# Two-layer transformer trunk with linear, windowed and memory attention and MLPs

A Trainium2 kernel in Tile, and a series of changes to it. Each change is traced through the code, then its result is given.

The kernel builds one list, `items`, of weight blocks and input pieces, and a single Python loop walks it: DMA loads, `prep` and `split` are traced several items ahead, and `mm` is traced when the item's turn comes. `split` turns F32 data into a high and a low F32R part, and TensorE accumulates high-high, high-low and low-high products in PSUM banks of the tags `main` and `aux`, four slots each. Generator tasks (attention heads, norms, hidden activations) and the closures in `later` are stepped between the matmuls, with ScalarE doing table functions and copies and VectorE the arithmetic. `seven` runs a seven-product block scheme for the output and down projections and adds its sums to the residual tiles `x[t][g]`. Semaphores follow from the recorded accesses, and each tag's slots pass from one tile to the next when the earlier tile's last access is done.

## The inputs

The reference program's inputs, by name, type and shape:

~~~text
x: float32 [1, 256, 2048]
mem: float32 [1, 256, 2048]
mem_norm_g: float32 [2048]
attn_norm_g: float32 [2, 2048]
w_in_gla: float32 [1, 2048, 5648]
w_gate_up: float32 [1, 16, 1024]
b_gate: float32 [1, 1024]
gla_out_norm_g: float32 [1, 384]
w_in_swa: float32 [1, 2048, 2432]
sinks: float32 [1, 24]
w_mem_kv: float32 [2, 2048, 1024]
w_out: float32 [2, 2048, 2048]
mlp_norm_g: float32 [2, 2048]
w_up: float32 [2, 2048, 8192]
w_down: float32 [2, 8192, 2048]
final_norm_g: float32 [2048]
~~~

## The kernel

This version passes the check below. Parts that the changes do not touch are left out, as marked.

~~~python
from contextlib import ExitStack
import numpy as np
import concourse.bass as bass
import concourse.tile as tile
from concourse import mybir
from concourse.masks import make_identity
from concourse._compat import with_exitstack
F32 = mybir.dt.float32
F32R = mybir.dt.float32r
AF = mybir.ActivationFunctionType
ALU = mybir.AluOpType
AX = mybir.AxisListType.X
P = 128
T = 256
D = 2048
NK = 16
EPS = 1e-5
XSCALE = 128.0 ** -0.5
WR = 8
LOAD_AHEAD = 13
PREP_AHEAD = 7
SPLIT_AHEAD = 5
SLOTS = 6
MEM_AT = (10, 15)
WARM = 11
HALVED = 5
GLA_ORDER = []
# ... lines 28 to 36 left out
SWA_COLS = [1536, 1664, 1792] + [1920 + 128 * j for j in range(4)] + [128 * j for j in range(12)]
OUT_ROWS = [[0, 1, 2, 3, 4, 5, 6, 7, 8, 12, 13, 14, 15, 9, 10, 11],
            [12, 13, 14, 15, 0, 1, 2, 3, 4, 5, 6, 7, 8, 9, 10, 11]]
A21, A11, A22, A12, S3, GG, S2, S4 = range(8)
FAST = [(A11, "B11", 0, True, [(0, 0, 1)]),
        (GG, "T1", 1, True, [(1, 1, -1)]),
        (S2, "T2", 0, False, [(0, 1, -1)]),
        (S4, "B22", 1, False, [(0, 1, -1)]),
        (S3, "T3", 0, False, [(1, 1, -1)]),
        (A12, "B21", 1, True, [(0, 0, 1)]),
        (A22, "T4", 0, False, [(1, 0, 1)])]
WOVEN = [4, 4, 3, 2, 2, 1, 0]
WOVEN_FIRST = [6, 4, 2, 2, 1, 1, 0]
WOVEN_MEM = [3, 3, 2, 2, 2, 1, 0]
FAST_OUT = [0, 1, 3, 2, 4, 5, 6]
WOVEN_OUT = [2, 2, 1, 1, 1, 1, 0]
CHUNKS = [0, 1, 2, 3, 8, 9, 10, 11, 4, 5, 6, 7, 12, 13, 14, 15]
CHUNKS_UP = [0, 1, 2, 3, 4, 5, 6, 7, 12, 13, 14, 15, 8, 9, 10, 11]
TURNED = 8
class Item:
    def __init__(self, src, width, split=None, mm=None, into=None, tile=None, prep=None, then=None,
                 load=None):
        self.src, self.width, self.split, self.mm = src, width, split, mm
        self.into, self.tile, self.prep, self.then, self.load = into, tile, prep, then, load
@with_exitstack
def trunk_kernel(ctx: ExitStack, tc: tile.TileContext, a, out):
    nc = tc.nc
    pe, act, dve, pool_e = nc.tensor, nc.scalar, nc.vector, nc.gpsimd
    small = ctx.enter_context(tc.tile_pool(name="small", bufs=1))
    cp = ctx.enter_context(tc.tile_pool(name="cp", bufs=1))
    sp = ctx.enter_context(tc.tile_pool(name="sp", bufs=1))
    wp = ctx.enter_context(tc.tile_pool(name="wp", bufs=4))
    tp = ctx.enter_context(tc.tile_pool(name="tp", bufs=3))
    ps = ctx.enter_context(tc.tile_pool(name="ps", bufs=4, space=bass.MemoryType.PSUM))
    def bank(tag, name):
        return ps.tile([P, 512], F32, tag=tag, name=name)
    act.preload_act_table_set("natural_log_exp_and_others")
    def vec(name, shape, queue):
        t = small.tile(shape, F32, name=name + "_sb")
        queue.dma_start(t, a[name])
        return t
    gains = vec("gains", [P, 5, NK], act)
    G_MEM, G_ATT, G_MLP = 0, 1, 3
    o_gain = vec("o_gain", [P, 3], pool_e)
    sinks = vec("sinks", [P, 24], pool_e)
    ones = cp.tile([P, P], F32, name="ones")
    dve.memset(ones, 1.0)
    glr_tok = small.tile([P, 2, 24], F32, name="glr_tok")
    shift = small.tile([P, 1], F32, name="shift")
    dve.memset(shift, float(-22.5 * np.log(2.0)))
    ident = cp.tile([P, P], F32, name="ident")
# ... lines 88 to 91 left out
    def split_slot(which, name):
        pool = sp if which == "A" else S["phase"].pool
        return [pool.tile([P, 2 * T], F32R, tag=f"{which}{c}", name=f"{name}{c}") for c in range(NK)]
    def split_scaled(dst, src, g):
        act.activation(dst[:, 0:T], src, AF.Copy, scale=g)
        dve.scalar_tensor_tensor(dst[:, T:2 * T], src, g, dst[:, 0:T].bitcast(F32), ALU.mult, ALU.subtract)
    def split_plain(dst, src):
        act.activation(dst[:, 0:T], src, AF.Copy)
        dve.tensor_tensor(dst[:, T:2 * T], src, dst[:, 0:T].bitcast(F32), ALU.subtract)
    class Stats:
        def __init__(self, name):
            self.name = name
            self.ss = small.tile([P, 2, 4], F32, tag="st_ss", name=name + "_ss", bufs=2)
        def add(self, t, g, src):
            junk = tp.tile([P, 512], F32, tag="junk", name=self.name + "_sq", bufs=1)
            act.activation(junk, src, AF.Square, accum_out=self.ss[:, t, g:g + 1])
        def finish(self, t=slice(0, 2)):
            n = self.name
            v = small.tile([P, 2], F32, tag="st_v", name=n + "_v", bufs=2)[:, t]
            dve.tensor_reduce(v, self.ss[:, t, :], AX, ALU.add)
            self.tok = inv_sqrt(n, v, 1.0 / D)
            return self.tok
        def spread(self):
            r = S["phase"].pool.tile([P, T], F32, tag="rs", name=self.name + "_rs",
                                bufs=1 if self.name == "ax1" else 2)
            dve.tensor_copy(r, spread(self.tok, self.name))
            return r
    def spread(tok, name):
        b = bank("aux", name + "_ps")
        for t in range(2):
            w = tp.tile([P, P], F32, tag="st_w", name=f"{name}_w{t}", bufs=2)
# ... lines 123 to 125 left out
    def inv_sqrt(name, src, scale, r=None, v=None, w=None):
        if r is None:
            k = src.shape[1]
            r = small.tile([P, 2], F32, tag="is_r", name=name + "_r", bufs=4)[:, 0:k]
            v = small.tile([P, 2], F32, tag="is_v", name=name + "_v", bufs=2)[:, 0:k]
            w = small.tile([P, 2], F32, tag="is_w", name=name + "_w", bufs=2)[:, 0:k]
        dve.tensor_scalar(v, src, scale, EPS, ALU.mult, ALU.add)
        act.activation(w, v, AF.Ln, scale=2.0 ** -45)
        act.activation(r, w, AF.Exp, scale=-0.5, bias=shift[:, 0:1])
        dve.scalar_tensor_tensor(w, v, -0.5, r, ALU.mult, ALU.mult)
        dve.tensor_tensor(w, w, r, ALU.mult)
        dve.scalar_tensor_tensor(r, w, 1.5, r, ALU.add, ALU.mult)
        return r
    tasks = []
    def fm_halves(name, srcs, rhs, done, order=None, tag="main"):
        order = order or list(range(NK))
        st = {}
        def half(i):
            def mm(wh, wl):
                if i == 0:
                    st["acc"] = bank(tag, name + "_acc")
                acc = st["acc"]
                r = rhs()
                for k in range(8):
                    kk = 8 * i + k
                    rk = r[order[kk]]
                    pe.matmul(acc, wh[:, k * P:(k + 1) * P], rk, start=kk == 0, stop=False, skip_group_check=True)
                    pe.matmul(acc[:, T:2 * T], wl[:, k * P:(k + 1) * P], rk[:, 0:T], start=False, stop=kk == NK - 1,
                              skip_group_check=True)
                if i == 1:
                    done(acc)
            return Item(srcs[i], 1024, mm=mm)
        return [half(0), half(1)]
    def tm_halves(name, srcs, n, lhs, done, order=None, tag="main"):
        order = order or list(range(NK))
        st = {}
        def half(i):
            def mm(wh, wl):
                if i == 0:
                    st["acc"] = [bank(tag, f"{name}_acc{t}") for t in range(2)]
                r = lhs()
                for t in range(2):
                    for k in range(2):
                        rk = r[order[2 * i + k]]
                        h, l = wh[:, k * n:(k + 1) * n], wl[:, k * n:(k + 1) * n]
                        first, last = 2 * i + k == 0, 2 * i + k == NK - 1
                        acc = st["acc"][t][:, 0:n]
                        hi, lo = rk[:, t * P:(t + 1) * P], rk[:, T + t * P:T + (t + 1) * P]
                        pe.matmul(acc, hi, h, start=first, stop=False)
                        pe.matmul(acc, hi, l, start=False, stop=False)
                        pe.matmul(acc, lo, h, start=False, stop=last)
                if i == 7:
                    done(st["acc"])
            return Item(srcs[i], 2 * n, mm=mm)
        return [half(i) for i in range(8)]
    def combine(acc, name):
        u = S["phase"].pool.tile([P, T], F32, tag="u", name=name + "_u", bufs=2)
        act.activation(u, acc[:, T:2 * T], AF.Copy)
        t = S["phase"].pool.tile([P, T], F32, tag="t", bufs=4, name=name + "_t")
        dve.tensor_tensor(t, acc[:, 0:T], u, ALU.add)
        return t
    S = {}
    def put_out(c, src):
        S["os"][c] = S["phase"].pool.tile([P, 2 * T], F32R, tag=f"B{c}", name=f"os{c}")
        split_plain(S["os"][c], src)
    class Phase:
        def __init__(self, name):
            self.cm = tc.tile_pool(name=name, bufs=1)
            self.pool = self.cm.__enter__()
# ... lines 195 to 197 left out
    dp = ctx.enter_context(tc.tile_pool(name="dp", bufs=1, space=bass.MemoryType.DRAM))
    kept = [dp.tile([P, 1024], F32, name=f"kept_{n}") for n in ("mk", "mv")]
    kept_ms = [dp.tile([P, 8 * T], F32, name=f"kept_ms{i}") for i in range(4)]
    def new_mkv(layer):
        pool = S["phase"].pool
        mkv[layer] = [pool.tile([P, 4, T], F32, tag="mk", name=f"mk{layer}"),
                      pool.tile([P, 2, 512], F32, tag="mv", name=f"mv{layer}")]
    def flat(layer, i):
        return mkv[layer][i].rearrange("p a b -> p (a b)")
    def fetch_mkv():
        new_mkv(1)
        act.dma_start(flat(1, 1), kept[1])
        k = S["phase"].pool.tile([P, 4, 384], F32, tag="wpt", name="mk1_tok", bufs=1).rearrange("p a b -> p (a b)")
# ... lines 211 to 213 left out
        for h in (0, 2):
# ... lines 215 to 219 left out
            act.activation(mkv[1][0][:, h:h + 2, :].rearrange("p h m -> p (h m)"), b, AF.Copy)
    def act_item(src, first, n, key, gain, start=None):
        def split(raw):
            if start:
                start()
            for j in range(n):
                c = first + j
                split_scaled(S[key][c], raw[:, j * T:(j + 1) * T], gains[:, gain, c:c + 1])
        return Item(src, n * T, split=split)
    def mem_items():
        def item(i):
            def start():
                if i == 0:
                    S["ms"] = split_slot("B", "ms")
            it = act_item(a["mem"][:, 4 * T * i:4 * T * (i + 1)], 4 * i, 4, "ms", G_MEM, start)
            scale_split = it.split
            def split(raw):
                scale_split(raw)
                for j in range(4):
                    pool_e.dma_start(kept_ms[i][:, 2 * T * j:2 * T * (j + 1)], S["ms"][4 * i + j].bitcast(F32))
            it.split = split
            return it
        return [item(i) for i in range(4)]
    def mem_stat_items():
        def item(t, i):
            def split(raw):
                if t == i == 0:
                    S["mem_st"] = Stats("mem")
                for j in range(2):
                    S["mem_st"].add(t, 2 * i + j, raw[:, j * 512:(j + 1) * 512])
                if t == i == 1:
                    S["mem_st"].finish()
            return Item(a["mem_tok"][t, :, i * 1024:(i + 1) * 1024], 1024, split=split)
        return [item(t, i) for t in range(2) for i in range(2)]
    def x_tok_items():
        def item(t, g):
            def into():
                x[t][g] = cp.tile([P, 512], F32, name=f"x{t}{g}")
                return x[t][g]
            def split(raw):
                if t == g == 0:
                    S["st"] = Stats("ax0")
                S["st"].add(t, g, raw)
                if (t, g) == (1, 3):
                    S["st"].finish()
            return Item(a["x_tok"][t, :, g * 512:(g + 1) * 512], 512, split=split, into=into, tile=lambda: x[t][g])
        return [item(t, g) for t in range(2) for g in range(4)]
    def mem_halves():
# ... lines 268 to 280 left out
    def mem_later():
        ms = [None] * NK
        def done(i):
            def f(accs):
                w = S["phase"].pool.tile([P, 2, 512], F32, tag="relu", name=f"kept{i}", bufs=1)
                for t in range(2):
                    act.activation(w[:, t, :], accs[t], AF.Copy, scale=S["mem_st"].tok[:, t:t + 1])
                act.dma_start(kept[i], w.rearrange("p t n -> p (t n)"))
            return f
        def fetch(i):
            def load():
                for j in range(4):
                    c = 4 * i + j
                    ms[c] = sp.tile([P, 2 * T], F32R, tag=f"A{c}", name=f"ms1{c}")
# ... lines 295 to 300 left out
    def xattn_task(layer, h, xq):
# ... lines 302 to 309 left out
        nd = small.tile([P, 2, 2], F32, tag="xnd", name="xnd", bufs=2)
# ... lines 311 to 313 left out
        if layer == 0:
            p = pool.tile([P, 512], F32, tag="gl_e", name="xp").rearrange("p (t m) -> p t m", t=2)
        else:
            p = pool.tile([P, 2, T], F32, tag="xp", name="xp", bufs=1)
        for t in range(2):
            act.activation(p[:, t, :], s3[:, t, :], AF.Exp, bias=nm[:, t:t + 1], scale=XSCALE, accum_out=d[:, t:t + 1])
        dve.reciprocal(d, d)
        for t in range(2):
            dve.tensor_scalar(p[:, t, :], p[:, t, :], d[:, t:t + 1], None, ALU.mult)
        yield
        yield
        yield
        b = bank("aux", f"xt{layer}{h}")
        for m in range(2):
            for t in range(2):
                pe.transpose(b[:, m * T + t * P:m * T + (t + 1) * P], p[:, t, m * P:(m + 1) * P], ident)
        if layer == 0:
            pt = pool.tile([P, 2, 2, P], F32, tag="gl_cs", name="xpt").rearrange("p m t i -> p m (t i)")
        else:
            pt = pool.tile([P, 2, T], F32, tag="xpt", name="xpt", bufs=1)
# ... lines 334 to 340 left out
    def gla_halves():
        hs = []
        def v_done(g):
            def f(accs):
                if g == 0:
                    S["v"] = [S["phase"].pool.tile([P, 2, 512], F32, tag=f"v{i}", name=f"v{i}") for i in range(3)]
                for t in range(2):
                    w = min(388, 1536 - g * 388)
                    for i in range(3):
                        lo, hi = max(g * 388, i * 512), min(g * 388 + w, i * 512 + 512)
                        if lo < hi:
                            act.activation(S["v"][i][:, t, lo - i * 512:hi - i * 512],
                                           accs[t][:, lo - g * 388:hi - g * 388], AF.Copy,
                                           scale=S["st"].tok[:, t:t + 1])
                    if w < 388:
                        act.activation(glr_tok[:, t, 0:16], accs[t][:, w:388], AF.Copy, scale=S["st"].tok[:, t:t + 1])
                if g == 3:
                    tasks.append(gate_task())
# ... lines 359 to 378 left out
        def proj_done(job, idx):
            kind, h, j = job
            def f(acc):
                pool = S["phase"].pool
                if idx == 0:
                    S["r"] = S["st"].spread()
                    S["os"] = {}
                t = combine(acc, f"p{idx}")
                if kind == "k":
                    if j == 0:
                        S["kT", h] = pool.tile([P, 2, T], F32, tag="kT", name=f"kT{h}", bufs=2)
                    dve.tensor_tensor(S["kT", h][:, j, :], t, S["r"], ALU.mult)
                elif kind == "q":
                    if j == 0:
                        S["qT", h] = pool.tile([P, 2, T], F32, tag="qT", name=f"qT{h}", bufs=2)
                    dve.scalar_tensor_tensor(S["qT", h][:, j, :], t, 1.0 / 16, S["r"], ALU.mult, ALU.mult)
                    if j == 1:
                        tasks.append(gla_task(h))
                elif kind == "g":
                    sg = S["phase"].pool.tile([P, T], F32, tag="t", bufs=4, name=f"sg{idx}")
                    dve.tensor_tensor(t, t, S["r"], ALU.mult)
                    act.activation(sg, t, AF.Abs)
                    act.activation(sg, sg, AF.Exp, scale=-1.0)
                    act.activation(sg, sg, AF.Ln, bias=1.0)
                    dve.scalar_tensor_tensor(sg, t, 0.0, sg, ALU.min, ALU.subtract)
                    act.activation(sg, sg, AF.Exp)
                    dve.tensor_tensor(sg, t, sg, ALU.mult)
                    dve.scalar_tensor_tensor(sg, S["on", h][:, j, :], o_gain[:, j:j + 1], sg, ALU.mult, ALU.mult)
                    put_out(3 * h + j, sg)
                else:
                    xq = pool.tile([P, 2, T], F32, tag="kT", name=f"xq0{h}", bufs=2)[:, 0, :]
                    dve.tensor_tensor(xq, t, S["r"], ALU.mult)
                    tasks.append(xattn_task(0, h, xq))
# ... lines 412 to 420 left out
    def gate_task():
# ... lines 422 to 424 left out
        glr = pool.tile([P, T], F32, name="glr")
        dve.memset(glr, 1.0)
        S["wg"] = pool.tile([P, T], F32, name="wg")
# ... lines 428 to 433 left out
    def gla_task(h):
        pool = S["phase"].pool
        def tmp(name, shape, bufs=1):
            return pool.tile(shape, F32, tag=name, name=f"{name}{h}", bufs=bufs)
# ... lines 438 to 451 left out
        xb = small.tile([P, 2], F32, tag="gl_xb", name=f"gl_xb{h}", bufs=1)
        dve.tensor_tensor(xb, cs[:, :, 0, 127], cs[:, :, 0, 63], ALU.subtract)
        dve.tensor_scalar(xb, xb, 1.0 / 16, None, ALU.mult)
        ex = S["phase"].pool.tile([P, 2, P], F32, tag="t", bufs=4, name=f"ex{h}")
# ... lines 456 to 486 left out
        for j in range(3):
# ... lines 488 to 493 left out
            sq.append(S["phase"].pool.tile([P, T], F32, tag="sq", name=f"gsq{h}{j}", bufs=2))
# ... lines 495 to 502 left out
        inv_sqrt(f"go{h}", b[:, 0:T], 1.0 / 384, r, *[S["phase"].pool.tile([P, T], F32, tag="t", bufs=4, name=f"go{h}_{z}") for z in "vw"])
# ... lines 504 to 507 left out
    def start_swa():
        pool = S["phase"].pool
        dist = pool.tile([P, 384], F32, name="dist")
# ... lines 511 to 519 left out
        S["kd"] = [pool.tile([P, T], F32, name=f"kd{g}") for g in range(3)]
        S["vt"] = pool.tile([P, 2, 256], F32, name="vt")
        S["os"] = {}
        tasks.append(fetch_mkv())
    def kv_task(c, t):
# ... lines 525 to 536 left out
        for _ in range(3):
            yield
        b = bank("aux", f"vt{c}")
        for i in range(2):
            pe.transpose(b[:, i * P:(i + 1) * P], t[:, i * P:(i + 1) * P], ident)
        dve.tensor_copy(S["vt"][:, :, (c - 1) * P:c * P], b.rearrange("p (i f) -> p i f", i=4)[:, 0:2, :])
    def swa_task(c, qs):
        pool = S["phase"].pool
        yield
        yield
        g = c // 4
        kd, dist = S["kd"][g], S["dist"]
        st = small.tile([P, 3, 4, 2], F32, tag="wst", name="wst", bufs=2)
        nm, d, es = st[:, 0], st[:, 1], st[:, 2]
        pp = pool.tile([P, 4, 384], F32, tag="wp", name="wp", bufs=2)
        bs = [bank("aux", f"ws{2 * c + i}") for i in range(4)]
        for j in range(2):
            for cols, keys in ((slice(0, P), slice(0, P)), (slice(P, 384), slice(0, T))):
                for i in (2 * j, 2 * j + 1):
                    r = slice(64 * (i % 2), 64 * (i % 2) + 64)
                    qc = slice(0, P) if cols.start == 0 else slice(P, T)
                    pe.matmul(bs[i][:, cols], qs[j][r, qc], kd[r, keys], start=True, stop=True)
        for i in range(4):
            slope = float(np.exp2(np.float32(-8.0 * (2 * c + i + 1) / 24)))
            dve.scalar_tensor_tensor(pp[:, i, :], dist, -slope, bs[i][:, 0:384], ALU.mult, ALU.add)
        yield
        dve.tensor_reduce(nm[:, :, 0], pp[:, :, 0:P], AX, ALU.max)
        dve.tensor_reduce(nm[:, :, 1], pp[:, :, P:384], AX, ALU.max)
        sk = sinks[:, 2 * c:2 * c + 4].unsqueeze(2).to_broadcast([P, 4, 2])
        dve.tensor_tensor(nm, nm, sk, ALU.max)
        dve.tensor_tensor(es, sk, nm, ALU.subtract)
        dve.tensor_scalar(nm, nm, -1.0, None, ALU.mult)
        act.activation(es, es, AF.Exp)
        for i in range(4):
            for t, cols in ((0, slice(0, P)), (1, slice(P, 384))):
                act.activation(pp[:, i, cols], pp[:, i, cols], AF.Exp, bias=nm[:, i, t:t + 1],
                               accum_out=d[:, i, t:t + 1])
        yield
        dve.tensor_tensor(d, d, es, ALU.add)
        dve.reciprocal(d, d)
        for i in range(4):
            for t, cols in ((0, slice(0, P)), (1, slice(P, 384))):
                dve.tensor_scalar(pp[:, i, cols], pp[:, i, cols], d[:, i, t:t + 1], None, ALU.mult)
        yield
        yield
        pt = pool.tile([P, 4, 384], F32, tag="wpt", name="wpt", bufs=1)
        for i in range(4):
            b = bank("aux", f"wt{c}{i}")
            for j in range(3):
                pe.transpose(b[:, j * P:(j + 1) * P], pp[:, i, j * P:(j + 1) * P], ident)
            act.activation(pt[:, i, :], b[:, 0:384], AF.Copy)
        yield
        yield
        vt = S["vt"][:, :, 64 * (g + 1):64 * (g + 2)]
        bs = [bank("aux", f"wo{c + j}") for j in range(2)]
        for j in range(2):
            for z in range(2):
# ... lines 594 to 602 left out
    def swa_halves():
        hs = []
        def done(idx):
            def f(acc):
                if idx == 0:
                    S["phase"].close()
                    S["phase"] = Phase("swa")
                pool = S["phase"].pool
                if idx == 0:
                    S["st"].finish()
                    S["r"] = S["st"].spread()
                    start_swa()
                t = combine(acc, f"s{idx}")
                if idx < 3:
                    kv = pool.tile([P, T], F32, tag="kv", name=f"kv{idx}", bufs=3)
                    dve.tensor_tensor(kv, t, S["r"], ALU.mult)
                    tasks.append(kv_task(idx, kv))
                elif idx < 7:
                    q = pool.tile([P, T], F32, tag="xq", name=f"xq1{idx}", bufs=3)
                    dve.tensor_tensor(q, t, S["r"], ALU.mult)
                    tasks.append(xattn_task(1, idx - 3, q))
                else:
                    q = pool.tile([P, T], F32, tag="q", name=f"q{idx}", bufs=4)
                    dve.scalar_tensor_tensor(q, t, 0.125, S["r"], ALU.mult, ALU.mult)
                    S["q", idx] = q
                    if idx % 2 == 0:
                        tasks.append(swa_task(idx - 8, [S["q", idx - 1], q]))
            return f
        jobs = [fm_halves(f"s{idx}", [a["w_swa"][idx, i] for i in range(2)], lambda: S["xs"], done(idx), CHUNKS)
                for idx in range(len(SWA_COLS))]
        return late_start(jobs)
# ... lines 634 to 647 left out
    def norm_split(g, name, gain):
        for j in range(0, 4, 2):
# ... lines 650 to 653 left out
            for i in range(2):
                c = 4 * g + j + i
                S["xs"][c] = sp.tile([P, 2 * T], F32R, tag=f"A{c}", name=f"{name}{c}")
# ... lines 657 to 670 left out
    def seven(label, pairs, order, sums, block, mult, room, ended):
        held = {}
        def item(idx, u, pair):
            o, name, which, first, uses = FAST[idx]
            def mm(wh, wl):
                if u == 0 and pair not in sums:
                    sums[pair] = {}
                if u == 0 and which not in sums[pair]:
                    sums[pair][which] = bank("main", f"{label}{pair}{which}")
                acc = sums[pair][which]
                mult(acc, u, o, wh, wl, first and u == 0, u == 1)
                if u == 1:
                    def take():
                        for t, col, sign in uses:
                            dst = x[t][2 * pair + col]
                            if sign > 0:
                                dve.tensor_tensor(dst, acc, dst, ALU.add)
                            else:
                                dve.tensor_tensor(dst, dst, acc, ALU.subtract)
                            ended(name, pair, col)
                    later.append([1, take])
            def tile_of(kind):
                return lambda *_: held[kind, pair, u]
            def new(kind):
                def f():
                    held[kind, pair, u] = room(kind, pair, u)
                    return held[kind, pair, u]
                return f
            def plus(other):
                return lambda raw: pool_e.dma_start(held["sum", pair, u], block(pair, u, other), accum_op=ALU.add)
            def first_sum():
                dve.tensor_tensor(held["sum", pair, u], held["sum", pair, u], held["b12", pair, u], ALU.add)
            def third_sum(raw):
                dve.tensor_tensor(held["b12", pair, u], held["b12", pair, u], raw, ALU.add)
            if name == "B11":
                return Item(block(pair, u, "B11"), 1024, mm=mm, into=new("sum"), tile=tile_of("sum"))
            if name == "T1":
                return Item(block(pair, u, "B12"), 1024, mm=mm, into=new("b12"), tile=tile_of("sum"),
                            prep=first_sum, then=plus("B22"))
            if name == "T2":
                return Item(None, 1024, mm=mm, tile=tile_of("sum"), then=plus("B21"))
            if name == "T4":
                return Item(None, 1024, mm=mm, tile=tile_of("sum"))
            if name == "T3":
                return Item(None, 1024, mm=mm, tile=tile_of("b12"))
            if name == "B22":
                return Item(block(pair, u, "B22"), 1024, mm=mm, then=third_sum)
            return Item(block(pair, u, name), 1024, mm=mm)
        return [item(idx, u, pair) for idx in order for u in range(2) for pair in pairs]
# ... lines 720 to 728 left out
    def out_halves(layer):
        rows = OUT_ROWS[layer]
        wo = a["w_out"]
        def out_group(g, parts, ended):
            st = {}
            def part(i):
                def mm(wh, wl):
                    if i == parts[0]:
                        st["acc"] = [bank("main", f"o{layer}{g}_acc{t}") for t in range(2)]
                        if (g, i) == (0, 0):
                            tasks.append(operands_task())
                    for t in range(2):
                        for k in range(2):
                            rk = S["os"][rows[2 * i + k]]
                            h, l = wh[:, k * 512:(k + 1) * 512], wl[:, k * 512:(k + 1) * 512]
                            acc = st["acc"][t]
                            first, last = (i, k) == (parts[0], 0), (i, k) == (parts[-1], 1)
                            hi, lo = rk[:, t * P:(t + 1) * P], rk[:, T + t * P:T + (t + 1) * P]
                            pe.matmul(acc, hi, h, start=first, stop=False)
                            pe.matmul(acc, hi, l, start=False, stop=False)
                            pe.matmul(acc, lo, h, start=False, stop=last)
                    if i == parts[-1]:
                        add_residual(g, st["acc"])
                        ended(g)
                return Item(wo[layer, g, i], 1024, mm=mm)
            return [part(i) for i in parts]
        left = {}
        def scratch(tag):
            pool = S["phase"].pool
            if tag == "mk":
                return pool.tile([P, 4, T], F32, tag="mk", name="o_sum0").rearrange("p a b -> p (a b)")
            if tag == "mv" or layer == 0:
                return pool.tile([P, 2, 512], F32, tag=tag, name=f"o_{tag}").rearrange("p a b -> p (a b)")
            t = pool.tile([P, 4, 384], F32, tag=tag, name=f"o_{tag}", bufs=2 if tag == "wp" else 1)
            return t.rearrange("p a b -> p (a b)")[:, 0:1024]
        def operands_task():
            for _ in range(3):
                yield
            for u in range(2):
# ... lines 768 to 781 left out
                for i, o in enumerate((S3, GG, S2, S4)):
                    c = 8 + 4 * u + i
                    left[u, o] = sp.tile([P, 2 * T], F32R, tag=f"A{c}", name=f"o{layer}left{u}{i}")
# ... lines 785 to 788 left out
                yield
        def mult(acc, u, o, wh, wl, first, last):
            for c in range(2):
                if (u, o) in left:
                    r, k = left[u, o], c * P
                else:
                    half, t = {A11: (0, 0), A12: (1, 0), A22: (1, 1)}[o]
                    r, k = S["os"][rows[4 * u + 2 * half + c]], t * P
                hi, lo = r[:, k:k + P], r[:, T + k:T + k + P]
                h, l = wh[:, c * 512:(c + 1) * 512], wl[:, c * 512:(c + 1) * 512]
                pe.matmul(acc, hi, h, start=first and c == 0, stop=False, skip_group_check=True)
                pe.matmul(acc, hi, l, start=False, stop=False, skip_group_check=True)
                pe.matmul(acc, lo, h, start=False, stop=last and c == 1, skip_group_check=True)
        def block(pair, u, name):
            return wo[layer, 2 * pair + int(name[2]) - 1, 2 * u + int(name[1]) - 1]
        def room(kind, pair, u):
            if kind == "sum":
                return scratch(("mk", "mv")[u])
            return scratch(("v2", "v0")[u] if layer == 0 else "wp")
        def normed(g):
            tasks.append(norm_task(g, f"mx{layer}", G_MLP + layer))
        def ended(name, pair, col):
            if name in ("T3", "T4"):
                normed(2 * pair + col)
# ... lines 813 to 816 left out
    def mlp_halves(layer):
# ... lines 818 to 820 left out
        FULL = 8 if layer == 0 else 7
# ... lines 822 to 824 left out
        def up(n):
            st = {}
            def part(i):
                def mm(wh, wl):
                    if i == 0:
                        st["acc"] = [bank("aux", f"u{layer}{n}_acc{t}") for t in range(2)]
                    for t in range(2):
                        for k in range(2):
                            rk = S["xs"][CHUNKS_UP[2 * i + k]]
                            h, l = wh[:, k * 512:(k + 1) * 512], wl[:, k * 512:(k + 1) * 512]
                            hi, lo = rk[:, t * P:(t + 1) * P], rk[:, T + t * P:T + (t + 1) * P]
                            acc = st["acc"][t]
                            pe.matmul(acc, hi, h, start=i == k == 0, stop=False)
                            pe.matmul(acc, hi, l, start=False, stop=False)
                            pe.matmul(acc, lo, h, start=False, stop=2 * i + k == NK - 1)
                    if i == 7:
                        p = S["phase"].pool.tile([P, 2, 512], F32, tag="relu", name=f"p{layer}{n}", bufs=1)
                        for t in range(2):
                            act.activation(p[:, t, :], st["acc"][t], AF.Relu, scale=S["st"].tok[:, t:t + 1])
                        making[n] = hid_task(n, p)
                        tasks.append(making[n])
                return Item(a["w_up"][layer, n - TURNED, i], 1024, mm=mm)
            return [part(i) for i in range(8)]
        def up_turned(n):
            st = {}
            def done(j):
                def f(acc):
                    if n == j == 0:
                        S["st"].finish()
                        S["room"] = S["phase"].pool.tile([P, 4, T], F32, tag="relu", name=f"room{layer}", bufs=1)
                        dve.tensor_copy(S["room"][:, 0, :], spread(S["st"].tok, S["st"].name))
                    if j == 0:
                        st["q"] = S["phase"].pool.tile([P, 8, T], F32, tag="sq", name=f"q{layer}{n}", bufs=1)
                    r, w = S["room"][:, 0, :], S["room"][:, 1 + j % 2, :]
                    act.activation(w, acc[:, T:2 * T], AF.Copy)
                    def rest():
                        dve.tensor_tensor(w, acc[:, 0:T], w, ALU.add)
                        dve.scalar_tensor_tensor(w, w, 0.0, r, ALU.max, ALU.mult)
                        for i, o in enumerate((A11, A21) if j < 2 else (A12, A22)):
                            act.activation(st["q"][:, o, (j % 2) * P:(j % 2 + 1) * P], w[:, i * P:(i + 1) * P],
                                           AF.Square)
                        if j == 3:
                            making[n] = hid_operands(n, st["q"])
                            tasks.append(making[n])
                    if n < 2:
                        rest()
                    else:
                        later.append([0, rest])
                return f
            jobs = [fm_halves(f"u{layer}{n}{j}", [a["w_up_turned"][layer, 4 * n + j, i] for i in range(2)],
                              lambda: S["xs"], done(j), CHUNKS_UP, "main" if n < 2 else "aux") for j in range(4)]
            if n == 0:
                mm = jobs[0][0].mm
                def begin(wh, wl):
                    open_phase()
                    mm(wh, wl)
                jobs[0][0].mm = begin
                return [z[0] for z in jobs] + [z[1] for z in jobs]
            return [z for job in jobs for z in job]
        def hid_task(n, p):
# ... lines 885 to 887 left out
            q = pool.tile([P, 8, T], F32, tag="sq", name=f"q{layer}{n}", bufs=1)
# ... lines 889 to 899 left out
        def hid_operands(n, q):
            u = S["phase"].pool.tile([P, 7, 512], F32R, tag="hid", name=f"hid{layer}{n}", bufs=3)
# ... lines 902 to 916 left out
        def operand(n, o, c):
# ... lines 918 to 923 left out
            return u[:, o, c * P:(c + 1) * P], u[:, o, T + c * P:T + (c + 1) * P]
        def products(acc, n, o, wh, wl, first, last):
            for c in range(2):
                hi, lo = operand(n, o, c)
# ... lines 928 to 932 left out
        def down_fast(e):
            def block(pair, u, name):
                return wd[layer, e, 2 * pair + int(name[2]) - 1, 2 * u + int(name[1]) - 1]
            def mult(acc, u, o, wh, wl, first, last):
                products(acc, 2 * e + u, o, wh, wl, first, last)
            def room(kind, pair, u):
                return S["phase"].pool.tile([P, 1024], F32, tag=f"{kind}{pair}{u}", name=f"{kind}{layer}{e}{pair}{u}")
            def ended(name, pair, col):
                if e == 7 and name in ("T3", "T4"):
                    tasks.append(norm_end_task(2 * pair + col))
            return seven(f"d{layer}{e}", range(2), range(7), sums, block, mult, room, ended)
        LAST = [(14 + i // 2, (A11, A21) if i % 2 == 0 else (A12, A22)) for i in range(4)]
        def down_plain(g):
            st = {}
            def part(i):
                def mm(wh, wl):
                    if i == 0:
                        if g == 0:
                            S["gfin"] = []
                            for z in range(2):
                                f = S["phase"].pool.tile([P, 1024], F32, tag=f"sum0{z}", name=f"gfin{z}")
                                act.dma_start(f, a["g_fin"][:, z * 1024:(z + 1) * 1024])
                                S["gfin"] += [f[:, 0:512], f[:, 512:1024]]
                        st["acc"] = [bank("main", f"d{layer}7{g}_acc{t}") for t in range(2)]
                    for t in range(2):
                        n, o = LAST[i]
                        products(st["acc"][t], n, o[t], wh, wl, i == 0, i == 3)
                    if i == 3:
                        add_residual(g, st["acc"])
                        finish(g)
                return Item(wd[layer, 7, g, i], 1024, mm=mm)
            return [part(i) for i in range(4)]
        def finish(g):
            if g == 0:
                S["st"] = Stats("fin")
            for t in range(2):
                S["st"].add(t, g, x[t][g])
                dve.tensor_tensor(x[t][g], x[t][g], S["gfin"][g], ALU.mult)
        def last_group(hs, at):
            f = [None] * 4
            acc = {}
            def fetch(i):
                def split(raw):
                    f[i] = [[sp.tile([P, 512], F32R, tag=f"A{4 * i + 2 * z + k}", name=f"f{i}{z}{k}") for k in range(2)]
                            for z in range(2)]
                    for k in range(2):
                        r = raw[:, k * 512:(k + 1) * 512]
                        act.activation(f[i][0][k], r, AF.Copy)
                        dve.tensor_tensor(f[i][1][k], r, f[i][0][k].bitcast(F32), ALU.subtract)
                return Item(wd[layer, 7, 3, i], 1024, split=split)
            def part(t, i, cols, last):
                def mm(wh, wl):
                    if i == 0:
                        acc[t] = bank("main", f"last_acc{t}{cols.start}")
                        if cols.start == 0:
                            fin_begin(t)
                    n, o = LAST[i]
                    for c in range(2):
                        hi, lo = operand(n, o[t], c)
                        h, l = f[i][0][c][:, cols], f[i][1][c][:, cols]
                        z = acc[t][:, cols]
                        pe.matmul(z, hi, h, start=i == 0 and c == 0, stop=False, skip_group_check=True)
                        pe.matmul(z, hi, l, start=False, stop=False, skip_group_check=True)
                        pe.matmul(z, lo, h, start=False, stop=i == 3 and c == 1, skip_group_check=True)
                    if i == 3:
                        fin_part(t, acc[t], cols, last)
                return Item(None, 0, mm=mm)
# ... lines 1000 to 1005 left out
        def fin_begin(t):
            fin[t] = small.tile([P, 8], F32, tag="fin", name=f"fin{t}", bufs=2)
            pre = fin[t][:, 0:1]
            dve.tensor_reduce(pre, S["st"].ss[:, t, 0:3], AX, ALU.add)
            dve.tensor_scalar(pre, pre, 1.0 / D, EPS, ALU.mult, ALU.add)
        def fin_part(t, acc, cols, last):
            pre, ss, v, b, w, c, r0, r = [fin[t][:, i:i + 1] for i in range(8)]
            xl = x[t][3][:, cols]
            dve.tensor_tensor(xl, acc[:, cols], xl, ALU.add)
            junk = tp.tile([P, 512], F32, tag="junk", name=f"fin_sq{t}", bufs=1)
            if last:
                dve.tensor_scalar(b, pre, 2.0 ** -45, None, ALU.mult)
            act.activation(junk[:, cols], xl, AF.Square, accum_out=ss)
            dve.tensor_scalar(v if last else pre, ss, 1.0 / D, pre, ALU.mult, ALU.add)
            if last:
                act.activation(w, ss, AF.Ln, scale=2.0 ** -45 / D, bias=b)
                act.activation(r0, w, AF.Exp, scale=-0.5, bias=shift[:, 0:1])
            dve.tensor_tensor(xl, xl, S["gfin"][3][:, cols], ALU.mult)
            if last:
                dve.scalar_tensor_tensor(c, r0, v, r0, ALU.mult, ALU.mult)
                dve.tensor_scalar(c, c, -0.5, 1.5, ALU.mult, ALU.add)
# ... lines 1027 to 1041 left out
        for g in range(4):
            if g == 3:
                last_group(hs, len(hs) - 8)
            else:
                hs += down_plain(g)
        return hs
    S["phase"] = Phase("gla")
    S["xs"] = split_slot("A", "ax0")
    x = [[None] * 4, [None] * 4]
    items = gla_halves() + out_halves(0) + mlp_halves(0) + swa_halves() + out_halves(1) + mlp_halves(1)
    n = len(items)
    raw, hi, lo = {}, {}, {}
    later = []
    def load(i):
        h = items[i]
        if h.load:
            h.load()
# ... lines 1059 to 1063 left out
        raw[i] = wp.tile([P, 1024], F32, tag="wr", name="wr", bufs=WR)
        nc.sync.dma_start(raw[i][:, 0:h.width], h.src)
    def prep(i):
        if items[i].prep:
            items[i].prep()
    def split(i):
# ... lines 1070 to 1073 left out
        r = h.tile() if h.tile else raw.pop(i)
# ... lines 1075 to 1077 left out
        hi[i] = wp.tile([P, 1024], F32R, tag="wh", name="wh", bufs=SLOTS)
        lo[i] = wp.tile([P, 1024], F32R, tag="wl", name="wl", bufs=SLOTS)
# ... lines 1080 to 1101 left out
    for i in range(n):
# ... lines 1103 to 1108 left out
        if items[i].mm:
            step_later()
            step_tasks()
            items[i].mm(hi.pop(i, None), lo.pop(i, None))
    S["phase"].close()
def _prepare(inputs):
    f = {k: np.asarray(v) for k, v in inputs.items()}
    def chunks(v):
        return np.ascontiguousarray(np.moveaxis(v.reshape(v.shape[:-1] + (NK, P)), -1, 0))
    def tokens(v):
        return np.ascontiguousarray(v[0].T.reshape(NK, P, T).transpose(1, 0, 2)).reshape(P, NK * T)
    def fm(w, cols=None, rows=None):
        w = w.reshape(NK, P, w.shape[1])
        if rows is not None:
# ... lines 1123 to 1127 left out
        return np.ascontiguousarray(w).reshape(len(w), 2, P, 1024)
    def tm(w, n, rows=None):
        f = w.shape[1]
        if rows is not None:
# ... lines 1132 to 1158 left out
def _build(a):
# ... lines 1160 to 1162 left out
    for name, v in a.items():
        arrays[f"in_{name}_dram"] = v
        aps[name] = nc.dram_tensor(f"in_{name}_dram", v.shape, F32, kind="ExternalInput").ap()
    out = nc.dram_tensor("out_0_dram", (2, P, D), F32, kind="ExternalOutput").ap()
# ... lines 1167 to 1176 left out
~~~

## The check

Each version is built for the chip and then run in the instruction-level simulator with its race detector on. The run must end, and the outputs must be finite and agree with the reference within bounds. A version can fail by a data race (a PSUM bank conflict among them), a semaphore race, a deadlock, NaN or inf, wrong values, a read of memory that it has not written, or a refusal by the build. The simulator fills memory that was never written with NaN and refuses most reads of bytes that still belong to an earlier tile. Tile gives a tile its slot at its first write; tiles of one tag take their slots in the order in which the code first writes them, while other ready work may be reordered; a deadlock over slots is found when the kernel is built.

## Change 1, to the kernel above

~~~diff
--- before.py
+++ after.py
@@ -103,7 +103,7 @@
             self.name = name
             self.ss = small.tile([P, 2, 4], F32, tag="st_ss", name=name + "_ss", bufs=2)
         def add(self, t, g, src):
-            junk = tp.tile([P, 512], F32, tag="junk", name=self.name + "_sq", bufs=1)
+            junk = tp.tile([P, 512], mybir.dt.bfloat16, tag="junk", name=self.name + "_sq", bufs=1)
             act.activation(junk, src, AF.Square, accum_out=self.ss[:, t, g:g + 1])
         def finish(self, t=slice(0, 2)):
             n = self.name
@@ -668,7 +668,7 @@
             for z in (1, 3):
                 yield
                 norm_split(z, "ax1", G_ATT + 1)
-    def seven(label, pairs, order, sums, block, mult, room, ended):
+    def seven(label, pairs, order, sums, block, mult, room, ended, opens=True, closes=True):
         held = {}
         def item(idx, u, pair):
             o, name, which, first, uses = FAST[idx]
~~~

The change makes the `junk` tile in `Stats.add` bfloat16 while `fin_part` keeps its own in `F32`, and gives `seven` two parameters, `opens` and `closes`, that nothing reads. Two things are to be checked: whether the sums in `self.ss` are independent of the dtype of `junk`, and whether the one slot of tag `junk` serves tiles of both dtypes.

`act.activation(junk, src, AF.Square, accum_out=self.ss[:, t, g:g + 1])` has two outputs. The elementwise one goes to `junk`, now 512 bfloat16 values; the other is one column of `self.ss`, a `[P, 2, 4]` tile that stays `F32`. The Trainium skill, page "ScalarE activation tables: per-element evaluation and per-set limits", states that the accumulator adds the fp32 results along the free dimension. Rounding to bfloat16 therefore touches `junk` alone. `finish` reduces `self.ss[:, t, :]` and `fin_begin` reduces `S["st"].ss[:, t, 0:3]`, so the sums keep their values.

Tag `junk` of pool `tp` has `bufs=1`. A tile is 512 × 4 = 2048 bytes per partition in `fin_part` and 512 × 2 = 1024 in `Stats.add`; the slot has the size of the larger, so both fit. Each tile has one accessor, the activation that writes it, and is released when that ends. The next tile then takes the slot, and no stale byte is read. `opens` and `closes` stand last with defaults, so the call in `down_fast`, with eight positional arguments, binds unchanged.

Verdict: it passes the check.

Result: the version passed the check.

## Change 2, to the kernel above

~~~diff
--- before.py
+++ after.py
@@ -1012,7 +1012,7 @@
             pre, ss, v, b, w, c, r0, r = [fin[t][:, i:i + 1] for i in range(8)]
             xl = x[t][3][:, cols]
             dve.tensor_tensor(xl, acc[:, cols], xl, ALU.add)
-            junk = tp.tile([P, 512], F32, tag="junk", name=f"fin_sq{t}", bufs=1)
+            junk = tp.tile([P, 512], mybir.dt.bfloat16, tag="junk", name=f"fin_sq{t}", bufs=1)
             if last:
                 dve.tensor_scalar(b, pre, 2.0 ** -45, None, ALU.mult)
             act.activation(junk[:, cols], xl, AF.Square, accum_out=ss)
@@ -1048,6 +1048,7 @@
     S["phase"] = Phase("gla")
     S["xs"] = split_slot("A", "ax0")
     x = [[None] * 4, [None] * 4]
+    rows = [None, None]
     items = gla_halves() + out_halves(0) + mlp_halves(0) + swa_halves() + out_halves(1) + mlp_halves(1)
     n = len(items)
     raw, hi, lo = {}, {}, {}
~~~

The change makes the `junk` tile in `fin_part` bfloat16 and adds a list `rows` to `trunk_kernel`. Two things are to be checked: whether `ss`, written through `accum_out`, keeps its value when the elementwise output is bfloat16 in a slot that `Stats.add` uses as `F32`, and whether every function that reads `rows` still gets its own binding.

In `fin_part`, `ss` is column 1 of `fin[t]`, a `[P, 8]` tile in `F32`, and `act.activation(junk[:, cols], xl, AF.Square, accum_out=ss)` fills it. The Trainium skill's page "ScalarE activation tables: per-element evaluation and per-set limits" has the accumulator add fp32 results, so the bfloat16 rounding falls only on the elementwise copy. What follows, `dve.tensor_scalar(v if last else pre, ss, 1.0 / D, pre, ALU.mult, ALU.add)` and the `AF.Ln` activation, reads `ss` and not `junk`. The one `junk` slot holds 512 × 4 = 2048 bytes for the `F32` tile of `Stats.add`; this tile needs 1024 and has a single writer, so the slot passes on once that write ends.

`rows = [None, None]` is a local of `trunk_kernel`. `out_halves` binds its own name first, `rows = OUT_ROWS[layer]`, and `out_group` and `mult`, nested inside it, index that nearer binding in `rows[2 * i + k]` and `rows[4 * u + 2 * half + c]`. In `_prepare`, `fm` and `tm` take `rows=None` as a parameter. Each reader keeps its own list.

Verdict: it passes the check.

Result: the version passed the check.

## Change 3, to the kernel above

~~~diff
--- before.py
+++ after.py
@@ -543,7 +543,6 @@
     def swa_task(c, qs):
         pool = S["phase"].pool
         yield
-        yield
         g = c // 4
         kd, dist = S["kd"][g], S["dist"]
         st = small.tile([P, 3, 4, 2], F32, tag="wst", name="wst", bufs=2)
@@ -577,6 +576,7 @@
         for i in range(4):
             for t, cols in ((0, slice(0, P)), (1, slice(P, 384))):
                 dve.tensor_scalar(pp[:, i, cols], pp[:, i, cols], d[:, i, t:t + 1], None, ALU.mult)
+        yield
         yield
         yield
         pt = pool.tile([P, 4, 384], F32, tag="wpt", name="wpt", bufs=1)
@@ -947,12 +947,12 @@
             def part(i):
                 def mm(wh, wl):
                     if i == 0:
-                        if g == 0:
-                            S["gfin"] = []
-                            for z in range(2):
-                                f = S["phase"].pool.tile([P, 1024], F32, tag=f"sum0{z}", name=f"gfin{z}")
-                                act.dma_start(f, a["g_fin"][:, z * 1024:(z + 1) * 1024])
-                                S["gfin"] += [f[:, 0:512], f[:, 512:1024]]
+                        S["st"] = Stats("fin")
+                        S["gfin"] = []
+                        for z in range(2):
+                            f = S["phase"].pool.tile([P, 1024], F32, tag=f"sum1{z}", name=f"gfin{z}")
+                            act.dma_start(f, a["g_fin"][:, z * 1024:(z + 1) * 1024])
+                            S["gfin"] += [f[:, 0:512], f[:, 512:1024]]
                         st["acc"] = [bank("main", f"d{layer}7{g}_acc{t}") for t in range(2)]
                     for t in range(2):
                         n, o = LAST[i]
@@ -963,8 +963,6 @@
                 return Item(wd[layer, 7, g, i], 1024, mm=mm)
             return [part(i) for i in range(4)]
         def finish(g):
-            if g == 0:
-                S["st"] = Stats("fin")
             for t in range(2):
                 S["st"].add(t, g, x[t][g])
                 dve.tensor_tensor(x[t][g], x[t][g], S["gfin"][g], ALU.mult)
@@ -984,8 +982,8 @@
                 def mm(wh, wl):
                     if i == 0:
                         acc[t] = bank("main", f"last_acc{t}{cols.start}")
-                        if cols.start == 0:
-                            fin_begin(t)
+                    if i == 2 and cols.start == 0:
+                        fin_begin(t)
                     n, o = LAST[i]
                     for c in range(2):
                         hi, lo = operand(n, o[t], c)
~~~

The change moves one `yield` within `swa_task`, has `down_plain` create `Stats("fin")` and load `S["gfin"]` into `sum1` slots for every group, and runs `fin_begin` at `i == 2`. Two things are to be checked: whether the `sum1` slots are free for each `gfin` tile, and whether all three columns of `S["st"].ss` that `fin_begin` reduces were written in that tile.

`down_plain(g)` runs for `g` = 0, 1 and 2, and each group now allocates two `gfin` tiles under the tags `sum10` and `sum11`, one slot each. Part 3 of a group calls `finish(g)`, whose multiply reads `S["gfin"][g]`, and `hs += down_plain(g)` appends the next group's part 0 behind it. A new pair is written after `finish` has read the previous one, so the groups do not block each other there.

Each `S["st"] = Stats("fin")` takes a fresh `[P, 2, 4]` tile of tag `st_ss`, so there are three. `add` writes `self.ss[:, t, g:g + 1]`: column 0 of the first tile, column 1 of the second, column 2 of the third. `S["st"]` then names the third, and `fin_begin` runs `dve.tensor_reduce(pre, S["st"].ss[:, t, 0:3], AX, ALU.add)` over columns 0, 1 and 2. Two of those were never written in that tile. The tag has `bufs=2`, so the third tile sits in a used slot, and those columns still belong to earlier `st_ss` tiles. The reduce reads them and is refused.

Verdict: it reads memory that it has not written, or goes out of bounds.

Result: the version read memory that it had not written, or went out of bounds.

~~~text
RuntimeError: Attempt to read data for sbuf tensor fin_ss_18460 (id: 3238) accessed memory that's potentially conflicting with
  - ax1_ss_10191 (line 104, id: 1824)
  - fin_ss_18277 (line 104, id: 3200)
~~~
